# A change to a kernel

A Trainium2 kernel in Tile. Each change is traced through the code before it is run; then its result is given, and at the end why.

## The inputs

From the reference program:

~~~python
D_MODEL = 2048
BATCH = 1
SEQ = 128
DEPTH = 2
DEC_BATCH = 1
DEC_SEQ = 512
PAST_LEN = 128
GRID_W = 64
D_MIX = D_MODEL
H_A = 8
DK_A = 128
DV_A = 128
D_A = H_A * DV_A
CONV_K = 5
CHUNK = 64
H_B = 4
NOPE_B = 128
ROPE_B = 64
VD_B = 128
D_B = H_B * VD_B
Q_LORA = 384
KV_LORA = 256
Q_BLOCK = 128
ROPE_BASE = 10000.0
POOL_WINDOWS = (2, 4, 8, 16)
N_POOL = 4
D_C = D_MIX - D_A - D_B
GC = D_C // N_POOL
EPS = 1e-6
IN_SIZES = (D_A, D_A, D_A, D_A, 2 * H_A, 2 * H_A, Q_LORA, KV_LORA, ROPE_B, D_B, D_C, D_C)
IN_COLS = 4 * D_A + 4 * H_A + Q_LORA + KV_LORA + ROPE_B + D_B + 2 * D_C
F32 = jnp.float32
kernel_name = 'hybrid_deltanet_mla_pool_diffusion_step'
_drawn_inputs = setup_inputs
def setup_inputs(seed: int = 0) -> dict:
    key = jax.random.key(seed)
    ks = jax.random.split(key, 26)
    def nrm(k, shape, s):
        return s * jax.random.normal(k, shape, F32)
    dt = jnp.exp(jax.random.uniform(ks[12], (DEPTH, 2, H_A), F32, math.log(1e-3), math.log(1e-1)))
    return {
        'x_prompt': nrm(ks[0], (BATCH, SEQ, D_MODEL), 1.0),
        'x_sample': nrm(ks[1], (DEC_BATCH, DEC_SEQ, D_MODEL), 1.0),
        'cache_ckv': nrm(ks[2], (DEC_BATCH, DEPTH, PAST_LEN, KV_LORA), 1.0),
        'cache_kpe': nrm(ks[3], (DEC_BATCH, DEPTH, PAST_LEN, ROPE_B), 1.0),
        'state_delta_fwd': nrm(ks[4], (DEC_BATCH, DEPTH, H_A, DK_A, DV_A), 0.1),
        'state_delta_bwd': nrm(ks[5], (DEC_BATCH, DEPTH, H_A, DK_A, DV_A), 0.1),
        'c': nrm(ks[6], (DEC_BATCH, D_MODEL), 1.0),
        'c_ctx': nrm(ks[7], (D_MODEL,), 1.0),
        'w_ada': nrm(ks[8], (DEPTH, D_MODEL, 3 * D_MODEL), 0.5 * D_MODEL ** -0.5),
        'b_ada': nrm(ks[9], (DEPTH, 3 * D_MODEL), 0.02),
        'norm_pre': 1.0 + nrm(ks[10], (DEPTH, D_MODEL), 0.02),
        'norm_post': 1.0 + nrm(ks[11], (DEPTH, D_MODEL), 0.02),
        'w_in': nrm(ks[13], (DEPTH, D_MODEL, IN_COLS), D_MODEL ** -0.5),
        'conv_w': nrm(ks[14], (DEPTH, CONV_K, 3 * D_A), CONV_K ** -0.5),
        'a_log': jnp.log(jax.random.uniform(ks[15], (DEPTH, 2, H_A), F32, 1.0, 16.0)),
        'dt_bias': dt + jnp.log(-jnp.expm1(-dt)),
        'o_norm_a': 1.0 + nrm(ks[16], (DEPTH, DV_A), 0.02),
        'q_norm': 1.0 + nrm(ks[17], (DEPTH, Q_LORA), 0.02),
        'kv_norm': 1.0 + nrm(ks[18], (DEPTH, KV_LORA), 0.02),
        'w_uq': nrm(ks[19], (DEPTH, Q_LORA, H_B * (NOPE_B + ROPE_B)), Q_LORA ** -0.5),
        'w_ukv': nrm(ks[20], (DEPTH, KV_LORA, H_B * (NOPE_B + VD_B)), KV_LORA ** -0.5),
        'w_pool': nrm(ks[21], (DEPTH, N_POOL, GC, GC), GC ** -0.5),
        'pool_scale': 1.0 + nrm(ks[22], (DEPTH, D_C), 0.1),
        'w_out': nrm(ks[23], (DEPTH, D_MIX, D_MODEL), D_MIX ** -0.5),
    }
def setup_inputs(seed=0):
    import zlib
    import numpy as np
    out = dict(_drawn_inputs(seed))
    spreads = {}
    factors = {'cache_ckv': 7.607,
     'cache_kpe': 8.0,
     'state_delta_bwd': 2.734,
     'norm_post': 7.169,
     'o_norm_a': 8.0,
     'q_norm': 8.0,
     'kv_norm': 2.975,
     'pool_scale': 3.178}
    for name, (base, spread) in spreads.items():
        noise = np.random.default_rng([zlib.crc32(name.encode()), seed]).standard_normal(out[name].shape)
        drawn = base * np.exp(spread * noise) if base else spread * noise
        out[name] = __import__('jax').numpy.asarray(drawn.astype(out[name].dtype))
    for name, factor in factors.items():
        out[name] = (out[name] * factor).astype(out[name].dtype)
    return out
~~~

## The kernel

This version passes the check below. Parts that the changes do not touch are left out, as marked.

~~~python
import math
from contextlib import ExitStack
import concourse.bass as bass
import concourse.tile as tile
from concourse import mybir
F32 = mybir.dt.float32
F32R = mybir.dt.float32r
I32 = mybir.dt.int32
AF = mybir.ActivationFunctionType
ALU = mybir.AluOpType
AX = mybir.AxisListType
PSUM = bass.MemoryType.PSUM
# ... lines 13 to 15 left out
TP = 128
TS = 512
T = TP + TS
NT = 5
H = 8
HB = 4
EPS = 1e-6
HT = T // 2
MAGIC = 0x5F3759DF
C_QA, C_KA, C_VA, C_ZA = 0, 1024, 2048, 3072
C_BA = 4096
C_CQ = 4128
C_CKV = 4512
C_KPE = 4768
C_ZB = 4832
C_XC = 5344
C_ZC = 5856
KQW = 642
POOLW = 664
SM_SCALE = (128 + 64) ** -0.5
DK_EPS = 128 * EPS
def toff(t):
    return 0 if t == 0 else 2 + 128 * t
class Body:
# ... lines 40 to 45 left out
    def nm(self, s):
        self.n += 1
        return f"{s}_{self.lab}_{self.n}"
    def rsqrt(self, y, x, t):
        v = self.nc.vector
        v.tensor_scalar(t.bitcast(I32), x.bitcast(I32), 1, None, op0=ALU.arith_shift_right)
        v.tensor_scalar(y.bitcast(I32), t.bitcast(I32), -1, MAGIC, op0=ALU.mult, op1=ALU.add)
        for _ in range(3):
            v.tensor_tensor(t, y, y, op=ALU.mult)
            v.scalar_tensor_tensor(t, t, -0.5, x, op0=ALU.mult, op1=ALU.mult)
# ... lines 56 to 63 stand in the diff
        return self.accp.tile([128, 512], F32, tag="acc", name=self.nm("acc"))
    def dram(self, shape, nm):
        return self.drp.tile(shape, F32, name=self.nm(nm))
    def bcast_rows(self, ap2d, n):
        return ap2d.partition_broadcast(n)
    def main(self):
        tc, nc, a = self.tc, self.nc, self.a
        with ExitStack() as es:
            P = lambda *x, **k: es.enter_context(tc.tile_pool(*x, **k))
            self.cp = P(name="const", bufs=1)
            self.hhp = P(name="hh", bufs=32)
            self.wp = P(name="wp", bufs=1)
            self.smp = P(name="smp", bufs=2)
            self.drp = P(name="drp", bufs=1, space=bass.MemoryType.DRAM)
            self.adp = P(name="adp", bufs=1)
            self.consts()
            with tc.tile_pool(name="xy0", bufs=5) as self.xyp, tc.tile_pool(name="psA", bufs=2, space=PSUM) as self.psp:
                with tc.tile_pool(name="ad0", bufs=3) as adx:
                    self.ada_start(adx)
                self.load_x0()
                with tc.tile_pool(name="hst", bufs=2) as self.stp:
                    self.h_phase(0)
            for l in range(DEPTH):
                self.phase_a(l)
                with tc.tile_pool(name=f"xy{l+1}", bufs=5) as self.xyp:
                    self.phase_b(l)
                    if l + 1 < DEPTH:
                        with tc.tile_pool(name=f"psH{l}", bufs=2, space=PSUM) as self.psp, tc.tile_pool(name=f"hst{l}", bufs=2) as self.stp:
                            self.h_phase(l + 1)
    def consts(self):
# ... lines 94 to 96 left out
        self.ident = cs[:, 0:128]
# ... lines 98 to 106 left out
        self.misc = self.cp.tile([128, 20], F32, name="misc")
# ... lines 108 to 115 left out
        with self.tc.tile_pool(name="cst", bufs=2) as st, self.tc.tile_pool(name="cps", bufs=2, space=PSUM) as pp:
# ... lines 117 to 135 left out
            th = st.tile([32, 128], F32, tag="th", name=self.nm("th"))
# ... lines 137 to 142 left out
    def ada_start(self, adx):
        nc, a = self.nc, self.a
        for s in range(8):
            p = self.psp.tile([128, 512], F32, tag="ad", name=self.nm("pad"))
# ... lines 147 to 155 left out
    def ada_block(self, l, b):
        nc, a = self.nc, self.a
        W = 256
        self.lab = f"ada{l}b{b}"
        ac = self.adp.tile([128, 2, W], F32, tag="ac", name=self.nm("ac"), bufs=1)
        for kc in range(8):
            w = self.adp.tile([128, 2, W], F32, tag="w", name=self.nm("adw"), bufs=2)
            nc.sync.dma_start(w, a["w_ada"][l, kc * 256:(kc + 1) * 256, b * W:(b + 1) * W].rearrange("(k p) n -> p k n", p=128))
            for k in range(2):
                kk = kc * 2 + k
                for v in range(2):
                    if kk == 0:
# ... lines 168 to 174 stand in the diff
        nc.sync.dma_start(self.modd[l][:, b * W:(b + 1) * W].unsqueeze(0), o)
    def load_x0(self):
        nc, a = self.nc, self.a
        self.xt = []
        for t in range(NT):
            x = self.xyp.tile([128, D], F32, tag="xy", name=self.nm("xy"))
            nc.sync.dma_start(x, a["x_prompt"][0] if t == 0 else a["x_sample"][0, (t - 1) * 128:t * 128, :])
            self.xt.append(x)
    def h_phase(self, l):
# ... lines 184 to 190 left out
        p = self.psp.tile([128, 512], F32, tag="hp", name=self.nm("hp"))
        nc.tensor.transpose(p[:, :112], r, self.ident[:112, :112])
# ... lines 193 to 206 left out
        rs = self.stp.tile([128, NT], F32, tag="rs", name=self.nm("rs"))
        tt = self.stp.tile([128, NT], F32, tag="tt", name=self.nm("tt"))
# ... lines 209 to 214 left out
        for k in range(NK):
# ... lines 216 to 222 left out
            hf = self.stp.tile([128, T], F32, tag="hf", name=self.nm("hf"))
            nc.vector.tensor_scalar(hf[:, :TP], pb[:, (k % 4) * 128:(k % 4 + 1) * 128], acl[:, 0, k:k + 1], bc[:, 0, k:k + 1], op0=ALU.mult, op1=ALU.add)
            nc.vector.tensor_scalar(hf[:, TP:], pa, acl[:, 1, k:k + 1], bc[:, 1, k:k + 1], op0=ALU.mult, op1=ALU.add)
            hi, lo = self.split_tok(hf)
            self.hh.append(hi)
            self.hl.append(lo)
    def split_tok(self, hf):
        nc = self.nc
        hi = self.hhp.tile([128, T], F32R, tag="hh", name=self.nm("hi"))
        lo = self.hhp.tile([128, T], F32R, tag="hh", name=self.nm("lo"))
        nc.scalar.activation(hi, hf, AF.Copy)
        nc.gpsimd.tensor_tensor(lo, hf, hi.bitcast(F32), op=ALU.subtract)
        return hi, lo
    def wsplit(self, raw):
        nc = self.nc
        hi = self.wp.tile([128, 512], F32R, tag="whi", name=self.nm("whi"), bufs=3)
        lo = self.wp.tile([128, 512], F32R, tag="wlo", name=self.nm("wlo"), bufs=3)
        nc.scalar.activation(hi, raw, AF.Copy)
        nc.gpsimd.tensor_tensor(lo, raw, hi.bitcast(F32), op=ALU.subtract)
        return hi, lo
    def win(self, l, srcs):
        nc, a = self.nc, self.a
        M = sum(n for _, n in srcs)
        pp = [self.acc(), self.acc()]
        for kc in range(2):
            raw = self.wp.tile([128, 8, 128], F32, tag="raw", name=self.nm("raw"), bufs=2)
            o = 0
            for c0, n in srcs:
                nc.sync.dma_start(raw[:, :, o:o + n], a["w_in"][l, kc * 1024:(kc + 1) * 1024, c0:c0 + n].rearrange("(k p) m -> p k m", p=128))
                o += n
            if M < 128:
                nc.gpsimd.memset(raw[:, :, M:128], 0.0)
            for q in range(2):
                hi, lo = self.wsplit(raw[:, q * 4:(q + 1) * 4, :].rearrange("p k m -> p (k m)"))
                for hf in range(2):
                    sl = slice(hf * HT, (hf + 1) * HT)
                    for k in range(4):
                        kk = kc * 8 + q * 4 + k
                        wh, wl = hi[:, k * 128:(k + 1) * 128], lo[:, k * 128:(k + 1) * 128]
                        ph = pp[hf][:, :HT]
                        nc.tensor.matmul(ph, wh, self.hh[kk][:, sl], start=(kk == 0), stop=False)
# ... lines 264 to 278 stand in the diff
        pp = self.win(l, [(c0, 128)])
        cp = self.cpads[self.ncp % len(self.cpads)]
        self.ncp += 1
        nc.scalar.activation(cp[:, 2:130], pp[0][:, 0:128], AF.Copy)
        nc.scalar.activation(cp[:, 132:324], pp[0][:, 128:HT], AF.Copy)
        nc.scalar.activation(cp[:, 324:644], pp[1][:, :HT], AF.Copy)
        ac = self.comp.tile([128, KQW], F32, tag="ac", name=self.nm("ac"), bufs=1)
        w = lambda t: self.cw[:, l, t * 24 + ci:t * 24 + ci + 1]
# ... lines 287 to 338 stand in the diff
        self.lab = f"gate{l}"
        pp = self.win(l, [(C_KPE, 64), (C_BA, 32)])
        gk = self.mp.tile([96, T], F32, tag="mq", name=self.nm("gk"), bufs=2)
        for hf in range(2):
            nc.scalar.activation(gk[:, hf * HT:(hf + 1) * HT], pp[hf][:96, :HT], AF.Copy)
        p = self.ps()
        pv = p[:, :480].rearrange("p (t c) -> p t c", t=NT)
        for t in range(NT):
            nc.tensor.transpose(pv[:, t], gk[:, t * 128:(t + 1) * 128], self.ident[:96, :96])
        gt = self.mp.tile([128, NT, 96], F32, name=self.nm("gt"))
        nc.scalar.activation(gt, pv, AF.Copy)
        self.gt = gt
        nc.sync.dma_start(a["new_kpe"][0, l], gt[:, 0, 0:64])
        self.gcp = self.comp
        G = lambda s: self.comp.tile([128, 16, NT], F32, name=self.nm(s))
        self.BT, self.NGC, self.EGC, self.EGL, self.EKG = G("BT"), G("NGC"), G("EGC"), G("EGL"), G("EKG")
        S = lambda s: self.mp.tile([128, NT, 16], F32, tag="gs", name=self.nm(s), bufs=6)
        e = S("e")
        nc.scalar.activation(e, gt[:, :, 64:80], AF.Exp, scale=-1.0)
        nc.vector.tensor_scalar(e, e, 1.0, None, op0=ALU.add)
        nc.vector.reciprocal(self.BT.rearrange("p c t -> p t c"), e)
        u = S("u")
        nc.vector.tensor_tensor(u, gt[:, :, 80:96], self.dtb[:, l].unsqueeze(1).to_broadcast([128, NT, 16]), op=ALU.add)
# ... lines 362 to 389 left out
        self.gcd = self.dram([2, 80, 128], "gcd")
        for i, src in enumerate((gc, self.EGC)):
# ... lines 392 to 396 left out
    def mla(self, l):
        nc, a, mp = self.nc, self.a, self.mp
# ... lines 399 to 401 left out
        for k in range(3):
            nc.sync.dma_start(wr[:, k], a["w_uq"][l, k * 128:(k + 1) * 128].rearrange("p (h c) -> p h c", h=HB)[:, :, 128:192])
            nc.gpsimd.tensor_scalar(wr[:, k], wr[:, k], self.misc[:, 2 + 3 * l + k:3 + 3 * l + k], 0.0, op0=ALU.mult, op1=ALU.add)
            pp = self.win(l, [(C_CQ + k * 128, 128)])
# ... lines 406 to 416 left out
        tt = self.small([128, NT], "tt")
# ... lines 418 to 422 left out
        for k in range(2):
            pp = self.win(l, [(C_CKV + k * 128, 128)])
# ... lines 425 to 480 left out
        for g0, g1 in ((0, 4), (4, 6)):
# ... lines 482 to 493 left out
        for pr in range(2):
# ... lines 495 to 499 left out
        for hd in range(HB):
            pr, hs = hd // 2, 64 * (hd % 2)
            wq = mp.tile([128, 3, 128], F32, tag="wq", name=self.nm("wq"), bufs=1)
            nc.sync.dma_start(wq, a["w_uq"][l, :, hd * 192:hd * 192 + 128].rearrange("(k p) c -> p k c", p=128))
            for k in range(3):
                nc.gpsimd.tensor_scalar(wq[:, k], wq[:, k], self.misc[:, 2 + 3 * l + k:3 + 3 * l + k], 0.0, op0=ALU.mult, op1=ALU.add)
            wk = mp.tile([128, 2, 256], F32, tag="wk", name=self.nm("wk"), bufs=2)
            nc.sync.dma_start(wk, a["w_ukv"][l, :, hd * 256:(hd + 1) * 256].rearrange("(k p) c -> p k c", p=128))
            qn = mp.tile([128, T], F32, tag="mq", name=self.nm("qn"), bufs=2)
            for hf in range(2):
                p = self.ps()
                for k in range(3):
                    nc.tensor.matmul(p[:, :HT], wq[:, k], cqT[:, k, hf * HT:(hf + 1) * HT], start=(k == 0), stop=(k == 2))
                nc.scalar.activation(qn[:, hf * HT:(hf + 1) * HT], p[:, :HT], AF.Copy)
            kn = mp.tile([128, T + 128], F32, tag="kn", name=self.nm("kn"), bufs=1)
            for hf in range(2):
                p = self.ps()
                for k in range(2):
                    nc.tensor.matmul(p[:, :384], wk[:, k, 0:128], ckv[:, k, hf * 384:(hf + 1) * 384], start=(k == 0), stop=(k == 1))
                nc.scalar.activation(kn[:, hf * 384:(hf + 1) * 384], p[:, :384], AF.Copy)
            v = mp.tile([128, 6, 128], F32, tag="v", name=self.nm("v"), bufs=1)
            for g0, g1 in ((0, 4), (4, 6)):
                p = self.ps()
                for t in range(g0, g1):
# ... lines 524 to 531 stand in the diff
                k0 = 0 if t == 0 else 128
                p = self.ps2()
                parts = [(0, 128)] if t == 0 else [(0, 320), (320, 320)]
                for b, (o, n) in enumerate(parts):
                    nc.tensor.matmul(p[:, b, :n], qn[:, qc], kn[:, k0 + o:k0 + o + n], start=True, stop=False)
                    nc.tensor.matmul(p[:, b, :n], qpT[hs:hs + 64, pr, qc], kpT.rearrange("p t c -> p (t c)")[hs:hs + 64, k0 + o:k0 + o + n], start=False, stop=True)
                nb, n = len(parts), parts[0][1]
                pv = p[:, 0:nb, 0:n]
                mx = self.small([128, 1], "mx")
                sm = self.small([128, 1], "smx")
                nc.vector.tensor_reduce(mx, pv, axis=AX.XY if nb > 1 else AX.XY, op=ALU.max)
                nc.vector.tensor_tensor(mx, mx, nsrq[:, t:t + 1], op=ALU.mult)
                pe = mp.tile([128, T], F32, tag="pe", name=self.nm("pe"), bufs=2)
                pev = pe[:, :nk * 128]
                nc.scalar.activation(pev.rearrange("p (b n) -> p b n", b=nb), pv, AF.Exp, bias=mx, scale=srq[:, t:t + 1], accum_out=sm)
                nc.vector.reciprocal(sm, sm)
                nc.vector.tensor_scalar(pev, pev, sm, None, op0=ALU.mult)
                pt = self.ps2()
                for kt in range(nk):
                    nc.tensor.transpose(pt[:, kt // 4, (kt % 4) * 128:(kt % 4 + 1) * 128], pev[:, kt * 128:(kt + 1) * 128], self.ident)
                pts = mp.tile([128, 5, 128], F32, tag="pts", name=self.nm("pts"), bufs=1)
                n0 = min(nk, 4)
                nc.scalar.activation(pts[:, 0:n0].rearrange("p t c -> p (t c)"), pt[:, 0, 0:n0 * 128], AF.Copy)
                if nk > 4:
                    nc.vector.tensor_copy(pts[:, 4], pt[:, 1, 0:128])
# ... lines 557 to 564 stand in the diff
        nc.gpsimd.memset(self.XT, 0.0)
        self.XA = self.dp.tile([128, NT, 64], F32, name=self.nm("XA"))
        nc.gpsimd.memset(self.XA, 0.0)
    def delta(self, l, h, ins):
        nc, a, dp = self.nc, self.a, self.dp
        v = nc.vector
# ... lines 571 to 630 stand in the diff
        tmp = dp.tile([NP, 256], F32, tag="tmp", name=self.nm("tmp"), bufs=1)
        nc.scalar.dma_start(Tt.rearrange("p j i -> p (j i)"), sd[0].rearrange("a (b j) i -> (a b) (j i)", b=4))
        nc.scalar.dma_start(X.rearrange("p j i -> p (j i)"), a["eyes"])
        for j in range(31):
            n, m = 31 - j, j + 1
            tv = tmp[:, :n * m].rearrange("p (n m) -> p n m", n=n)
            sh = [NP, n, m]
            v.tensor_tensor(tv, Tt[:, j, j + 1:32].unsqueeze(2).to_broadcast(sh), X[:, j, 0:m].unsqueeze(1).to_broadcast(sh), op=ALU.mult)
            v.tensor_tensor(X[:, j + 1:32, 0:m], X[:, j + 1:32, 0:m], tv, op=ALU.add)
# ... lines 640 to 650 stand in the diff
            nc.scalar.dma_start(XTf[q, :, q], sd[1].rearrange("a p c -> p a c")[q])
        Xn = dp.tile([128, 10, 32], F32, tag="Xn", name=self.nm("Xn"), bufs=1)
        nc.scalar.dma_start(Xn, sd[2].rearrange("a p c -> p a c"))
# ... lines 654 to 698 stand in the diff
            for t in range(NT):
                nc.tensor.matmul(p5v[A2, t], T2[C2, t], XT[C2, d, t, C2], start=True, stop=True)
        for d in range(2):
            C2, A2 = HH[1 - d], HH[d]
            if d:
# ... lines 704 to 783 stand in the diff
        pp = self.win(l, [(C_XC + g * 128, 128)])
        W = POOLW
        xp = self.dp.tile([128, W], F32, tag="qg", name=self.nm("xp"), bufs=2)
        for x0, x1 in ((0, 8), (136, 144), (656, 664)):
            nc.gpsimd.memset(xp[:, x0:x1], 0.0)
        nc.scalar.activation(xp[:, 8:136], pp[0][:, 0:128], AF.Copy)
        nc.scalar.activation(xp[:, 144:144 + HT - 128], pp[0][:, 128:HT], AF.Copy)
# ... lines 791 to 797 stand in the diff
            if win == 1:
                l0, h0 = lo + 1, hi
                i0, i1 = cur[:, l0 - 1:h0 - 1], cur[:, l0:h0]
            else:
                s = win // 2
                l0, h0 = lo + s, hi - s
                i0, i1 = cur[:, l0 - s:h0 - s], cur[:, l0 + s:h0 + s]
            nc.gpsimd.tensor_tensor(dst[:, l0:h0], i0, i1, op=ALU.add)
            cur, lo, hi = dst, l0, h0
            win *= 2
        for b0, n in ((8, 128), (144, 512)):
            nc.vector.tensor_tensor(cur[:, b0:b0 + 8], cur[:, b0:b0 + 8], self.edge[:, g, 0:8], op=ALU.mult)
            nc.vector.tensor_tensor(cur[:, b0 + n - 8:b0 + n], cur[:, b0 + n - 8:b0 + n], self.edge[:, g, 8:16], op=ALU.mult)
# ... lines 811 to 823 stand in the diff
            P = lambda *x, **k: es.enter_context(tc.tile_pool(*x, **k))
            self.lab = f"out{l}"
            bp = P(name=f"bp{l}", bufs=1)
            yps = P(name=f"yps{l}", bufs=7, space=PSUM)
            gr = bp.tile([32, 3, 128], F32, name=self.nm("gr"))
            for v in range(2):
                q = slice(16 * v, 16 * v + 16)
# ... lines 831 to 833 left out
            nc.vector.tensor_tensor(gr[:, 0], gr[:, 0], gr[:, 1], op=ALU.add)
# ... lines 835 to 838 left out
            for v in range(2):
                g = bp.tile([128, D], F32, name=self.nm("G"))
                nc.sync.dma_start(g, gd[v].partition_broadcast(128))
                G.append(g)
            oh, ol = [], []
            for k in range(NK):
                of = bp.tile([128, T], F32, tag="of", name=self.nm("of"), bufs=2)
                nc.sync.dma_start(of, self.od[k])
                hi, lo = self.split_tok(of)
# ... lines 848 to 851 left out
            for n in range(4):
                ns = slice(n * 512, (n + 1) * 512)
                yp = [yps.tile([128, 512], F32, tag="y", name=self.nm("yp")) for _ in range(NT)]
                for kc in range(8):
                    raw = self.wp.tile([128, 2, 512], F32, tag="raw", name=self.nm("raw"), bufs=2)
                    nc.sync.dma_start(raw, a["w_out"][l, kc * 256:(kc + 1) * 256, ns].rearrange("(k p) n -> p k n", p=128))
                    for k in range(2):
                        kk = kc * 2 + k
                        hi, lo = self.wsplit(raw[:, k])
# ... lines 861 to 869 left out
            z, rs, tt = (bp.tile([128, NT], F32, name=self.nm(x)) for x in ("z", "rs", "tt"))
# ... lines 871 to 873 left out
            for t in range(NT):
                xr = bp.tile([128, D], F32, tag="xr", name=self.nm("xr"), bufs=2)
                if l == 0:
                    src = a["x_prompt"][0] if t == 0 else a["x_sample"][0, (t - 1) * 128:t * 128, :]
                else:
                    src = self.x1d[t * 128:(t + 1) * 128, :]
                nc.sync.dma_start(xr, src)
                nc.vector.scalar_tensor_tensor(self.xt[t], self.xt[t], rs[:, t:t + 1], xr, op0=ALU.mult, op1=ALU.add)
                if l + 1 < DEPTH:
                    dst = self.x1d[t * 128:(t + 1) * 128, :]
                else:
                    dst = a["y_prompt"][0] if t == 0 else a["y_sample"][0, (t - 1) * 128:t * 128, :]
                nc.sync.dma_start(dst, self.xt[t])
def const_arrays():
# ... lines 888 to 899 left out
    for g, w in enumerate((2, 4, 8, 16)):
        lo = w // 2
        hi = w - 1 - lo
# ... lines 903 to 928 left out
~~~

## The check

Each version is built for the chip and then run in the instruction-level simulator with its race detector on. The run must end, and the outputs must be finite and agree with the reference within bounds. A version can fail by a data race, a semaphore race, a deadlock, NaN or inf, wrong values, a read of memory that it has not written, or a refusal by the build. The simulator fills memory that was never written with NaN and refuses most reads of bytes that still belong to an earlier tile. Tile gives a tile its slot at its first write; tiles of one tag take their slots in the order in which the code first writes them, while other ready work may be reordered; a deadlock over slots is found when the kernel is built. The race detector takes semaphore waits and drains, with what follows from them, as order. Queue order serves between TensorE's matmuls and transposes, except in the row-tile case below; on another engine it does not order a compute instruction's write after an earlier compute instruction's read, whatever the distance. It also counts as data races, when nothing orders them, two engines on one PSUM bank and 32-partition quadrant, reads included; two matmuls from different row tiles of one tiling mode into one bank and quadrant; and two Pool instructions in which different Q7 cores both read or both write the same 16 partitions, the cores being counted from each operand's start partition. A wait on an engine's compute instruction covers its earlier compute instructions. Most reads of SBUF or PSUM bytes last written under another tensor's name are refused, padding included.

## Change 1, to the kernel above

~~~diff
--- before.py
+++ after.py
@@ -56,8 +56,8 @@
             v.scalar_tensor_tensor(y, t, 1.5, y, op0=ALU.add, op1=ALU.mult)
     def small(self, shape, nm="sm", bufs=None):
         return self.smp.tile(shape, F32, tag=f"{nm}{'x'.join(map(str, shape[1:]))}", name=self.nm(nm))
-    def ps(self, w=512):
-        return self.psp.tile([128, 512], F32, tag="ps", name=self.nm("ps"))
+    def ps(self, tag="ps"):
+        return self.psp.tile([128, 512], F32, tag=tag, name=self.nm(tag), bufs=self.psb[tag])
     def ps2(self):
         return self.psp.tile([128, 2, 512], F32, tag="ps2", name=self.nm("ps2"), bufs=1)
     def acc(self):
@@ -168,7 +168,7 @@
                         nc.vector.tensor_scalar(ac[:, v], w[:, k], self.ccol[:, kk, v:v + 1], None, op0=ALU.mult)
                     else:
                         nc.vector.scalar_tensor_tensor(ac[:, v], w[:, k], self.ccol[:, kk, v:v + 1], ac[:, v], op0=ALU.mult, op1=ALU.add)
-        p = self.ps()
+        p = self.adps.tile([128, 512], F32, tag="adp", name=self.nm("adp"))
         nc.tensor.matmul(p[:1, :], self.ones[:, 0:1], ac.rearrange("p v n -> p (v n)"), start=True, stop=True)
         o = ac[0:1]
         nc.vector.tensor_copy(o.rearrange("p v n -> p (v n)"), p[:1, :])
@@ -264,15 +264,14 @@
                         nc.tensor.matmul(ph, wh, self.hl[kk][:, sl], start=False, stop=False)
                         nc.tensor.matmul(ph, wl, self.hh[kk][:, sl], start=False, stop=(kk == NK - 1))
         return pp
-    def silu_gate(self, l, c0, tag, bufs):
+    def silu_gate(self, l, c0):
         nc = self.nc
         pp = self.win(l, [(c0, 128)])
-        th = self.comp.tile([128, KQW], F32, tag="thc", name=self.nm("th"), bufs=1)
-        sz = self.comp.tile([128, T], F32, tag=tag, name=self.nm("sz"), bufs=bufs)
+        sz = self.comp.tile([128, T], F32, tag="sza", name=self.nm("sz"), bufs=2)
         for hf in range(2):
             sl = slice(hf * HT, (hf + 1) * HT)
-            nc.scalar.activation(th[:, sl], pp[hf][:, :HT], AF.Tanh, scale=0.5)
-            nc.vector.scalar_tensor_tensor(sz[:, sl], th[:, sl], 1.0, pp[hf][:, :HT], op0=ALU.add, op1=ALU.mult)
+            nc.scalar.activation(sz[:, sl], pp[hf][:, :HT], AF.Tanh, scale=0.5)
+            nc.vector.scalar_tensor_tensor(sz[:, sl], sz[:, sl], 1.0, pp[hf][:, :HT], op0=ALU.add, op1=ALU.mult)
         return sz
     def conv_tile(self, l, c0, ci, out):
         nc = self.nc
@@ -287,52 +286,51 @@
         nc.vector.tensor_scalar(ac, cp[:, 0:KQW], w(0), None, op0=ALU.mult)
         for t in range(1, 5):
             nc.vector.scalar_tensor_tensor(ac, cp[:, t:t + KQW], w(t), ac, op0=ALU.mult, op1=ALU.add)
-        th = self.comp.tile([128, KQW], F32, tag="thc", name=self.nm("thc"), bufs=1)
-        nc.scalar.activation(th, ac, AF.Tanh, scale=0.5)
-        nc.vector.scalar_tensor_tensor(out, th, 1.0, ac, op0=ALU.add, op1=ALU.mult)
+        nc.scalar.activation(out, ac, AF.Tanh, scale=0.5)
+        nc.vector.scalar_tensor_tensor(out, out, 1.0, ac, op0=ALU.add, op1=ALU.mult)
     def phase_a(self, l):
         tc, nc, a = self.tc, self.nc, self.a
         self.od = [self.dram([128, T], "od") for _ in range(NK)]
         with ExitStack() as es:
             P = lambda *x, **k: es.enter_context(tc.tile_pool(*x, **k))
             self.comp = P(name=f"com{l}", bufs=1)
-            self.psp = P(name=f"psp{l}", bufs=3, space=PSUM)
-            self.accp = P(name=f"accp{l}", bufs=3, space=PSUM)
+            self.accp = P(name=f"accp{l}", bufs=2 if l == 0 else 3, space=PSUM)
+            if l == 0:
+                self.adps = P(name="adps", bufs=1, space=PSUM)
             self.cpads = []
             self.ncp = 0
-            for i in range(2):
+            for i in range(1):
                 c = self.comp.tile([128, 646], F32, name=self.nm("cpad"))
                 for x0, x1 in ((0, 2), (130, 132), (644, 646)):
                     nc.gpsimd.memset(c[:, x0:x1], 0.0)
                 self.cpads.append(c)
-            with tc.tile_pool(name=f"mla{l}", bufs=1) as self.mp:
+            with tc.tile_pool(name=f"mla{l}", bufs=1) as self.mp, tc.tile_pool(name=f"psm{l}", bufs=3, space=PSUM) as self.psp:
+                self.psb = {"ps": 3}
                 self.gates(l)
                 self.mla(l)
-                kq0 = self.head_in(l, 0)
-            with tc.tile_pool(name=f"dl{l}", bufs=1) as self.dp:
+                nxt = self.head_in(l, 0)
+            with tc.tile_pool(name=f"dl{l}", bufs=1) as self.dp, tc.tile_pool(name=f"psd{l}", bufs=1, space=PSUM) as self.psp:
+                self.psb = {"pr": 1, "lv": 1, "rc": 2, "o": 1}
                 self.delta_init(l)
-                nxt = kq0
-                nb = 0
-                lo, hi = (16, 24) if l == 0 else (0, 0)
-                blocks = [(0, b) for b in range(16, 24)] + [(1, b) for b in range(24)] if l == 0 else []
                 for h in range(H):
                     self.delta(l, h, nxt)
                     if h + 1 < H:
                         nxt = self.head_in(l, h + 1)
-                    n1 = len(blocks) * (h + 1) // H
-                    for i in range(nb, n1):
-                        self.ada_block(*blocks[i])
-                    nb = n1
                 for g in range(4):
                     self.pool_group(l, g)
+                if l == 0:
+                    for b in range(16, 24):
+                        self.ada_block(0, b)
+                    for b in range(24):
+                        self.ada_block(1, b)
     def head_in(self, l, h):
         self.lab = f"in{l}h{h}"
         kq = self.comp.tile([128, 2, KQW], F32, tag="kq", name=self.nm("kq"), bufs=2)
         vT = self.comp.tile([128, KQW], F32, tag="vT", name=self.nm("vT"), bufs=1)
         self.conv_tile(l, C_KA + h * 128, 8 + h, kq[:, 0])
+        self.conv_tile(l, C_QA + h * 128, h, kq[:, 1])
         self.conv_tile(l, C_VA + h * 128, 16 + h, vT)
-        self.conv_tile(l, C_QA + h * 128, h, kq[:, 1])
-        sza = self.silu_gate(l, C_ZA + h * 128, "sza", 2)
+        sza = self.silu_gate(l, C_ZA + h * 128)
         return kq, vT, sza
     def gates(self, l):
         nc, a = self.nc, self.a
@@ -524,8 +522,7 @@
                     for k in range(2):
                         nc.tensor.matmul(p[:, (t - g0) * 128:(t - g0 + 1) * 128], ckv[:, k, t * 128:(t + 1) * 128], wk[:, k, 128:256], start=(k == 0), stop=(k == 1))
                 nc.vector.tensor_copy(v[:, g0:g1].rearrange("p t c -> p (t c)"), p[:, :(g1 - g0) * 128])
-            szb = self.silu_gate(l, C_ZB + hd * 128, "sza", 2)
-            ob = self.comp.tile([128, T], F32, tag="oT", name=self.nm("ob"), bufs=1)
+            szb = self.silu_gate(l, C_ZB + hd * 128)
             for t in range(NT):
                 qc = slice(t * 128, (t + 1) * 128)
                 nk = 1 if t == 0 else 5
@@ -557,8 +554,8 @@
                 po = self.ps()
                 for kt in range(nk):
                     nc.tensor.matmul(po[:, :128], v[:, k0 // 128 + kt], pts[:, kt], start=(kt == 0), stop=(kt == nk - 1))
-                nc.vector.scalar_tensor_tensor(ob[:, qc], po[:, :128], 0.5, szb[:, qc], op0=ALU.mult, op1=ALU.mult)
-            nc.sync.dma_start(self.od[8 + hd], ob)
+                nc.vector.scalar_tensor_tensor(szb[:, qc], po[:, :128], 0.5, szb[:, qc], op0=ALU.mult, op1=ALU.mult)
+            nc.sync.dma_start(self.od[8 + hd], szb)
     def delta_init(self, l):
         nc = self.nc
         self.XT = self.dp.tile([128, 2, NT, 128], F32, name=self.nm("XT"))
@@ -571,60 +568,62 @@
         kq, vT, sza = ins
         self.lab = f"d{l}h{h}"
         ident = self.ident
-        ktok = dp.tile([128, NT, 128], F32, tag="ktok", name=self.nm("ktok"), bufs=1)
-        vn = dp.tile([128, NT, 128], F32, tag="vn", name=self.nm("vn"), bufs=1)
-        ss = self.small([128, 2, NT], "ss")
-        for which, src in ((0, kq[:, 0]), (1, vT), (2, kq[:, 1])):
-            for g0, g1 in ((0, 4), (4, 5)):
-                p = self.ps()
-                for t in range(g0, g1):
-                    nc.tensor.transpose(p[:, (t - g0) * 128:(t - g0 + 1) * 128], src[:, toff(t):toff(t) + 128], ident)
-                if which != 1:
-                    for t in range(g0, g1):
-                        j = dp.tile([128, 128], F32, tag="dj", name=self.nm("dj"), bufs=1)
-                        nc.scalar.activation(j, p[:, (t - g0) * 128:(t - g0 + 1) * 128], AF.Square, accum_out=ss[:, which // 2, t:t + 1])
-                if which != 2:
-                    dst = (ktok if which == 0 else vn)[:, g0:g1].rearrange("p t c -> p (t c)")
-                    nc.scalar.activation(dst, p[:, :(g1 - g0) * 128], AF.Copy)
-        z, rs, tt, n05, iz, eo = (self.small([128, NT], x) for x in ("z", "rs", "tt", "n05", "iz", "eo"))
-        v.tensor_scalar(z, ss[:, 0], 4 * EPS, None, op0=ALU.add)
-        self.rsqrt(rs, z, tt)
-        v.scalar_tensor_tensor(n05, z, 0.5, rs, op0=ALU.mult, op1=ALU.mult)
-        v.tensor_tensor(iz, rs, rs, op=ALU.mult)
-        bneg, kgs = self.small([128, 2, NT], "bneg"), self.small([128, 2, NT], "kgs")
-        dh = lambda g: g.rearrange("p (d h) t -> p d h t", d=2)[:, :, h, :]
-        v.scalar_tensor_tensor(bneg, iz.unsqueeze(1).to_broadcast([128, 2, NT]), -1.0, dh(self.BT), op0=ALU.mult, op1=ALU.mult)
-        v.tensor_tensor(kgs, bneg, dh(self.EKG), op=ALU.mult)
-        v.tensor_scalar(eo, ss[:, 1], 4 * EPS, DK_EPS, op0=ALU.add, op1=ALU.mult)
-        nc.gpsimd.tensor_tensor(vn, vn, n05.unsqueeze(2).to_broadcast([128, NT, 128]), op=ALU.mult)
         E = []
         for d in range(2):
-            e = dp.tile([128, POOLW], F32, tag="E", name=self.nm("E"), bufs=2)[:, :T].rearrange("p (t c) -> p t c", t=NT)
+            e = dp.tile([128, POOLW], F32, tag="E", name=self.nm("E"), bufs=4)[:, :T].rearrange("p (t c) -> p t c", t=NT)
             nc.scalar.dma_start(e.rearrange("p t c -> p (t c)"), self.gcd[0].rearrange("(d h t) c -> d h (t c)", d=2, h=8)[d, h].partition_broadcast(128))
             for t in range(NT):
                 v.scalar_tensor_tensor(e[:, t], e[:, t], self.NGC[:, d * 8 + h, t:t + 1], self.mask[d], op0=ALU.add, op1=ALU.add)
             nc.scalar.activation(e, e, AF.Exp)
             E.append(e)
-        M = dp.tile([128, 2, NT, 128], F32, tag="M", name=self.nm("M"), bufs=1)
-        At = dp.tile([128, 2, NT, 128], F32, tag="At", name=self.nm("At"), bufs=2)
-        for t in range(NT):
-            p = self.ps()
+        ktok = dp.tile([128, NT, 128], F32, tag="ktok", name=self.nm("ktok"), bufs=2)
+        vn = dp.tile([128, NT, 128], F32, tag="vn", name=self.nm("vn"), bufs=2)
+        ss = self.small([128, 2, NT], "ss")
+        z, rs, tt, n05, iz, eo = (self.small([128, NT], x) for x in ("z", "rs", "tt", "n05", "iz", "eo"))
+        bneg, kgs = self.small([128, 2, NT], "bneg"), self.small([128, 2, NT], "kgs")
+        dh = lambda g: g.rearrange("p (d h) t -> p d h t", d=2)[:, :, h, :]
+        def to_tok(src, fn):
+            for g0, g1 in ((0, 4), (4, 5)):
+                p = self.ps("pr")
+                for t in range(g0, g1):
+                    nc.tensor.transpose(p[:, (t - g0) * 128:(t - g0 + 1) * 128], src[:, toff(t):toff(t) + 128], ident)
+                fn(p, g0, g1)
+        def sq(w):
+            def f(p, g0, g1):
+                for t in range(g0, g1):
+                    j = dp.tile([128, 128], F32, tag="dj", name=self.nm("dj"), bufs=1)
+                    nc.scalar.activation(j, p[:, (t - g0) * 128:(t - g0 + 1) * 128], AF.Square, accum_out=ss[:, w, t:t + 1])
+            return f
+        def cpy(dst):
+            def f(p, g0, g1):
+                nc.scalar.activation(dst[:, g0:g1].rearrange("p t c -> p (t c)"), p[:, :(g1 - g0) * 128], AF.Copy)
+            return f
+        def kf(p, g0, g1):
+            cpy(ktok)(p, g0, g1)
+            sq(0)(p, g0, g1)
+        to_tok(kq[:, 0], kf)
+        v.tensor_scalar(z, ss[:, 0], 4 * EPS, None, op0=ALU.add)
+        self.rsqrt(rs, z, tt)
+        v.scalar_tensor_tensor(n05, z, 0.5, rs, op0=ALU.mult, op1=ALU.mult)
+        v.tensor_tensor(iz, rs, rs, op=ALU.mult)
+        v.scalar_tensor_tensor(bneg, iz.unsqueeze(1).to_broadcast([128, 2, NT]), -1.0, dh(self.BT), op0=ALU.mult, op1=ALU.mult)
+        v.tensor_tensor(kgs, bneg, dh(self.EKG), op=ALU.mult)
+        At = [dp.tile([128, NT, 128], F32, tag="At", name=self.nm("At"), bufs=4) for _ in range(2)]
+        for t in range(NT):
+            p = self.ps("pr")
             o = toff(t)
             nc.tensor.matmul(p[:, :256], kq[:, 0, o:o + 128], kq[:, :, o:o + 128], start=True, stop=True)
             for d in range(2):
-                v.scalar_tensor_tensor(M[:, d, t], p[:, 0:128], bneg[:, d, t:t + 1], E[d][:, t], op0=ALU.mult, op1=ALU.mult)
-            for d in range(2):
-                v.scalar_tensor_tensor(At[:, d, t], p[:, 128:256], bneg[:, d, t:t + 1], E[d][:, t], op0=ALU.mult, op1=ALU.mult)
-        Mf = M.rearrange("p d t c -> p (d t) c")
+                v.scalar_tensor_tensor(At[d][:, t], p[:, 128:256], bneg[:, d, t:t + 1], E[d][:, t], op0=ALU.mult, op1=ALU.mult)
+                v.scalar_tensor_tensor(E[d][:, t], p[:, 0:128], bneg[:, d, t:t + 1], E[d][:, t], op0=ALU.mult, op1=ALU.mult)
+        M = E
         cd = dp.tile([128, 10, 32], F32, tag="cd", name=self.nm("cd"), bufs=1)
-        cdT = dp.tile([128, NT, 32], F32, tag="cdT", name=self.nm("cdT"), bufs=1)
         for b in range(4):
             q = slice(32 * b, 32 * b + 32)
-            nc.gpsimd.tensor_copy(cd[q], Mf[q, :, q])
-        v.transpose(cdT.rearrange("p t c -> p (t c)"), cd[:, 5:10].rearrange("p t c -> p (t c)"))
+            nc.scalar.activation(cd[q, 0:5], M[0][q, :, q], AF.Copy)
+            v.transpose(cd[q, 5:10], M[1][q, :, q])
         sd = self.drp.tile([3, 10, 128, 32], F32, tag="sd", name=self.nm("sd"), bufs=2)
-        nc.scalar.dma_start(sd[0, 0:5].rearrange("t p c -> p t c"), cd[:, 0:5])
-        nc.scalar.dma_start(sd[0, 5:10].rearrange("t p c -> p t c"), cdT)
+        nc.scalar.dma_start(sd[0].rearrange("t p c -> p t c"), cd)
         NP = 40
         Tt = dp.tile([NP, 32, 32], F32, tag="Tt", name=self.nm("Tt"), bufs=1)
         X = dp.tile([NP, 32, 32], F32, tag="X", name=self.nm("X"), bufs=1)
@@ -640,11 +639,27 @@
         v.tensor_copy(Tt.rearrange("p m i -> p i m"), X)
         av = lambda s, d: sd[s, 5 * d:5 * d + 5].rearrange("a (b j) i -> (a b) (j i)", b=4)
         fl = lambda x, d: x[20 * d:20 * d + 20].rearrange("p j i -> p (j i)")
-        nc.scalar.dma_start(av(1, 0), fl(Tt, 0))
         nc.scalar.dma_start(av(1, 1), fl(X, 1))
         nc.scalar.dma_start(av(2, 0), fl(X, 0))
+        nc.scalar.dma_start(av(1, 0), fl(Tt, 0))
         nc.scalar.dma_start(av(2, 1), fl(Tt, 1))
-        XT = self.XT
+        to_tok(vT, cpy(vn))
+        nc.gpsimd.tensor_tensor(vn, vn, n05.unsqueeze(2).to_broadcast([128, NT, 128]), op=ALU.mult)
+        to_tok(kq[:, 1], sq(1))
+        v.tensor_scalar(eo, ss[:, 1], 4 * EPS, DK_EPS, op0=ALU.add, op1=ALU.mult)
+        qg = []
+        for d in range(2):
+            g = dp.tile([128, POOLW], F32, tag="qg", name=self.nm("qg"), bufs=2)[:, :T]
+            nc.scalar.dma_start(g, self.gcd[1].rearrange("(d h t) c -> d h (t c)", d=2, h=8)[d, h].partition_broadcast(128))
+            nc.gpsimd.tensor_tensor(g[:, 0:128], g[:, 0:128], kq[:, 1, 0:128], op=ALU.mult)
+            nc.gpsimd.tensor_tensor(g[:, 128:], g[:, 128:], kq[:, 1, 130:642], op=ALU.mult)
+            qg.append(g)
+        st = {}
+        for d in range(2):
+            s = dp.tile([128, 128], F32, tag="s", name=self.nm("s"), bufs=6)
+            nc.scalar.dma_start(s, a["state_delta_fwd" if d == 0 else "state_delta_bwd"][0, l, h])
+            st[d] = s
+        XT, XA = self.XT, self.XA
         XTf = XT.rearrange("p d t c -> p (d t) c")
         for b in range(4):
             q = slice(32 * b, 32 * b + 32)
@@ -654,45 +669,42 @@
         for b in range(4):
             q = slice(32 * b, 32 * b + 32)
             d0 = 5 * (b // 2)
-            nc.scalar.dma_start(self.XA[q, :, 32 * (b % 2):32 * (b % 2) + 32], sd[2, d0:d0 + 5].rearrange("a p c -> p a c")[q])
+            nc.scalar.dma_start(XA[q, :, 32 * (b % 2):32 * (b % 2) + 32], sd[2, d0:d0 + 5].rearrange("a p c -> p a c")[q])
         B = [slice(32 * b, 32 * b + 32) for b in range(4)]
         pairs = [[(0, 1), (2, 3)], [(1, 0), (3, 2)]]
-        p1 = self.ps()
-        p1v = p1[:, :160].rearrange("p (t c) -> p t c", t=NT)
+        HH = [slice(0, 64), slice(64, 128)]
+        p1 = self.ps("lv")
+        vw = lambda i: p1[:, 160 * i:160 * (i + 1)].rearrange("p (t c) -> p t c", t=NT)
+        p1v, p2v, p3v = vw(0), vw(1), vw(2)
         for d in range(2):
             for t in range(NT):
                 for A, C in pairs[d]:
-                    nc.tensor.matmul(p1v[B[C], t], M[B[A], d, t, B[C]], Xn[B[A], 5 * d + t], start=True, stop=True)
+                    nc.tensor.matmul(p1v[B[C], t], M[d][B[A], t, B[C]], Xn[B[A], 5 * d + t], start=True, stop=True)
         T1 = dp.tile([128, NT, 32], F32, tag="T1", name=self.nm("T1"), bufs=1)
         v.tensor_copy(T1, p1v)
-        p2 = self.ps()
-        p3 = self.ps()
-        p2v = p2[:, :160].rearrange("p (t c) -> p t c", t=NT)
-        p3v = p3[:, :160].rearrange("p (t c) -> p t c", t=NT)
         for d in range(2):
             A, C = pairs[d][d]
             for t in range(NT):
                 nc.tensor.matmul(p2v[B[C], t], XT[B[C], d, t, B[C]], T1[B[C], t], start=True, stop=True)
+        for d in range(2):
             for A, C in pairs[d]:
                 for t in range(NT):
                     nc.tensor.matmul(p3v[B[A], t], T1[B[C], t], XT[B[C], d, t, B[C]], start=True, stop=True)
-        XA = self.XA
         for d in range(2):
             A, C = pairs[d][d]
             nc.scalar.activation(XA[B[C], :, 32 * (A % 2):32 * (A % 2) + 32], p2v[B[C]], AF.Copy)
         for d in range(2):
             for A, C in pairs[d]:
                 v.tensor_copy(XT[B[A], d, :, B[C]], p3v[B[A]])
-        p4 = self.ps()
+        p4 = self.ps("lv")
         p4v = p4[:, :320].rearrange("p (t c) -> p t c", t=NT)
-        HH = [slice(0, 64), slice(64, 128)]
         for d in range(2):
             C2, A2 = HH[1 - d], HH[d]
             for t in range(NT):
-                nc.tensor.matmul(p4v[C2, t], M[A2, d, t, C2], XA[A2, t], start=True, stop=True)
+                nc.tensor.matmul(p4v[C2, t], M[d][A2, t, C2], XA[A2, t], start=True, stop=True)
         T2 = dp.tile([128, NT, 64], F32, tag="T2", name=self.nm("T2"), bufs=1)
         nc.scalar.activation(T2, p4v, AF.Copy)
-        p5 = self.ps()
+        p5 = self.ps("lv")
         p5v = p5[:, :320].rearrange("p (t c) -> p t c", t=NT)
         for d in range(2):
             C2, A2 = HH[1 - d], HH[d]
@@ -704,80 +716,72 @@
                 nc.scalar.activation(XT[A2, d, :, C2], p5v[A2], AF.Copy)
             else:
                 v.tensor_copy(XT[A2, d, :, C2], p5v[A2])
-        qg = []
-        for d in range(2):
-            g = dp.tile([128, POOLW], F32, tag="qg", name=self.nm("qg"), bufs=2)[:, :T]
-            nc.scalar.dma_start(g, self.gcd[1].rearrange("(d h t) c -> d h (t c)", d=2, h=8)[d, h].partition_broadcast(128))
-            nc.gpsimd.tensor_tensor(g[:, 0:128], g[:, 0:128], kq[:, 1, 0:128], op=ALU.mult)
-            nc.gpsimd.tensor_tensor(g[:, 128:], g[:, 128:], kq[:, 1, 130:642], op=ALU.mult)
-            qg.append(g)
-        Z = dp.tile([128, 2, NT, 128], F32, tag="Z", name=self.nm("Z"), bufs=1)
-        st = {}
-        for d in range(2):
-            s = dp.tile([128, 128], F32, tag="s", name=self.nm("s"), bufs=9)
-            nc.scalar.dma_start(s, a["state_delta_fwd" if d == 0 else "state_delta_bwd"][0, l, h])
-            st[d, 1 if d == 0 else 4] = s
+        rc = [self.ps("rc") for _ in range(2)]
+        po = self.ps("o")
+        Z = {}
+        mo = self.small([128, NT], "mo")
+        nmm = 0
         for step in range(NT):
             for d in range(2):
                 t = 0 if step == 0 else (step if d == 0 else 5 - step)
                 hd = d * 8 + h
                 o = toff(t)
+                ks, zz, su = (rc[d][:, 128 * i:128 * (i + 1)] for i in range(3))
                 rv = dp.tile([128, 128], F32, tag="rv", name=self.nm("rv"), bufs=2)
                 if t == 0:
                     nc.scalar.activation(rv, vn[:, 0], AF.Copy, scale=-1.0)
                 else:
-                    p = self.ps()
-                    nc.tensor.matmul(p[:, :128], kq[:, 0, o:o + 128], st[d, t], start=True, stop=True)
-                    v.scalar_tensor_tensor(rv, p[:, :128], self.EGC[:, hd, t:t + 1], vn[:, t], op0=ALU.mult, op1=ALU.subtract)
-                pz = self.ps()
-                nc.tensor.matmul(pz[:, :128], XT[:, d, t], rv, start=True, stop=True)
-                nc.scalar.activation(Z[:, d, t], pz[:, :128], AF.Copy)
-                if step == NT - 1:
-                    continue
-                kg = dp.tile([128, 128], F32, tag="kg", name=self.nm("kg"), bufs=2)
-                nc.gpsimd.tensor_scalar(kg, ktok[:, t], kgs[:, d, t:t + 1], 0.0, op0=ALU.mult, op1=ALU.add)
-                pu = self.ps()
-                nc.tensor.matmul(pu[:, :128], kg, Z[:, d, t], start=True, stop=True)
-                sn = dp.tile([128, 128], F32, tag="s", name=self.nm("s"), bufs=9)
-                if t == 0:
-                    nc.scalar.activation(sn, pu[:, :128], AF.Copy)
-                    nc.sync.dma_start(a["new_state_fwd" if d == 0 else "new_state_bwd"][0, l, h], sn)
-                else:
-                    v.scalar_tensor_tensor(sn, st[d, t], self.EGL[:, hd, t:t + 1], pu[:, :128], op0=ALU.mult, op1=ALU.add)
-                    st[d, t + 1 if d == 0 else t - 1] = sn
-        pos = []
-        mo = self.small([128, NT], "mo")
-        for g0, g1 in ((0, 1), (1, 5)):
-            p = self.ps()
-            for t in range(g0, g1):
-                pt = p[:, (t - g0) * 128:(t - g0 + 1) * 128]
-                mms = []
+                    nc.tensor.matmul(ks, kq[:, 0, o:o + 128], st[d], start=True, stop=True)
+                    v.scalar_tensor_tensor(rv, ks, self.EGC[:, hd, t:t + 1], vn[:, t], op0=ALU.mult, op1=ALU.subtract)
+                nc.tensor.matmul(zz, XT[:, d, t], rv, start=True, stop=True)
+                Zt = dp.tile([128, 128], F32, tag="Z", name=self.nm("Z"), bufs=4)
+                nc.scalar.activation(Zt, zz, AF.Copy)
+                Z[d] = Zt
+                sn = None
+                if step < NT - 1:
+                    kg = dp.tile([128, 128], F32, tag="kg", name=self.nm("kg"), bufs=2)
+                    nc.gpsimd.tensor_scalar(kg, ktok[:, t], kgs[:, d, t:t + 1], 0.0, op0=ALU.mult, op1=ALU.add)
+                    nc.tensor.matmul(su, kg, Zt, start=True, stop=True)
+                    sn = dp.tile([128, 128], F32, tag="s", name=self.nm("s"), bufs=6)
+                    if t == 0:
+                        nc.scalar.activation(sn, su, AF.Copy)
+                        nc.sync.dma_start(a["new_state_fwd" if d == 0 else "new_state_bwd"][0, l, h], sn)
+                    else:
+                        v.scalar_tensor_tensor(sn, st[d], self.EGL[:, hd, t:t + 1], su, op0=ALU.mult, op1=ALU.add)
+                if t > 0:
+                    pt = po[:, (t - 1) * 128:t * 128]
+                    nc.tensor.matmul(pt, qg[d][:, t * 128:(t + 1) * 128], st[d], start=(nmm == 0), stop=False)
+                    nc.tensor.matmul(pt, At[d][:, t], Zt, start=False, stop=(nmm == 14))
+                    nmm += 2
+                    if sn is not None:
+                        st[d] = sn
+            if step == 0:
+                pt0 = rc[0][:, 384:512]
                 for d in range(2):
-                    if t > 0:
-                        mms.append((qg[d][:, t * 128:(t + 1) * 128], st[d, t]))
-                    mms.append((At[:, d, t], Z[:, d, t]))
-                for i, (x, y) in enumerate(mms):
-                    nc.tensor.matmul(pt, x, y, start=(i == 0), stop=(i == len(mms) - 1))
+                    nc.tensor.matmul(pt0, At[d][:, 0], Z[d], start=(d == 0), stop=(d == 1))
+                otok = dp.tile([128, POOLW], F32, tag="ot", name=self.nm("otok"), bufs=1)[:, :T].rearrange("p (t c) -> p t c", t=NT)
                 j = dp.tile([128, 128], F32, tag="dj", name=self.nm("dj"), bufs=1)
-                nc.scalar.activation(j, pt, AF.Square, accum_out=mo[:, t:t + 1])
-                pos.append(pt)
-        ro = self.small([128, NT], "ro")
+                nc.scalar.activation(j, pt0, AF.Square, accum_out=mo[:, 0:1])
+                v.tensor_copy(otok[:, 0], pt0)
+        for t in range(1, NT):
+            j = dp.tile([128, 128], F32, tag="dj", name=self.nm("dj"), bufs=1)
+            nc.scalar.activation(j, po[:, (t - 1) * 128:t * 128], AF.Square, accum_out=mo[:, t:t + 1])
+        v.tensor_copy(otok[:, 1:5].rearrange("p t c -> p (t c)"), po)
+        ro, tt2 = self.small([128, NT], "ro"), self.small([128, NT], "tt2")
         v.scalar_tensor_tensor(mo, mo, 1.0 / 128, eo, op0=ALU.mult, op1=ALU.add)
-        self.rsqrt(ro, mo, tt)
-        otok = dp.tile([128, POOLW], F32, tag="qg", name=self.nm("otok"), bufs=2)[:, :T].rearrange("p (t c) -> p t c", t=NT)
+        self.rsqrt(ro, mo, tt2)
         for t in range(NT):
             if t % 2:
-                nc.scalar.activation(otok[:, t], pos[t], AF.Copy, scale=ro[:, t:t + 1])
+                nc.scalar.activation(otok[:, t], otok[:, t], AF.Copy, scale=ro[:, t:t + 1])
             else:
-                v.tensor_scalar(otok[:, t], pos[t], ro[:, t:t + 1], None, op0=ALU.mult)
-        oT = self.comp.tile([128, T], F32, tag="oT", name=self.nm("oT"), bufs=1)
+                v.tensor_scalar(otok[:, t], otok[:, t], ro[:, t:t + 1], None, op0=ALU.mult)
         for g0, g1 in ((0, 4), (4, 5)):
-            p = self.ps()
+            p = self.ps("o")
             for t in range(g0, g1):
                 nc.tensor.transpose(p[:, (t - g0) * 128:(t - g0 + 1) * 128], otok[:, t], ident)
             sl = slice(g0 * 128, g1 * 128)
-            v.scalar_tensor_tensor(oT[:, sl], p[:, :(g1 - g0) * 128], self.misc[:, l:l + 1], sza[:, sl], op0=ALU.mult, op1=ALU.mult)
-        nc.sync.dma_start(self.od[h], oT)
+            v.scalar_tensor_tensor(sza[:, sl], p[:, :(g1 - g0) * 128], self.misc[:, l:l + 1], sza[:, sl], op0=ALU.mult, op1=ALU.mult)
+        nc.sync.dma_start(self.od[h], sza)
     def pool_group(self, l, g):
         nc, a = self.nc, self.a
         self.lab = f"pool{l}g{g}"
@@ -791,7 +795,7 @@
         nc.scalar.activation(xp[:, 144 + HT - 128:656], pp[1][:, :HT], AF.Copy)
         cur = xp
         lo, hi = 0, W
-        sb = [self.dp.tile([128, W], F32, tag="E", name=self.nm("psm"), bufs=2) for _ in range(2)]
+        sb = [self.dp.tile([128, W], F32, tag="E", name=self.nm("psm"), bufs=4) for _ in range(2)]
         win = 1
         for lev in range(g + 1):
             dst = sb[lev % 2]
@@ -811,13 +815,12 @@
         nc.vector.scalar_tensor_tensor(cur[:, 8:656], cur[:, 8:656], 1.0 / win, xp[:, 8:656], op0=ALU.mult, op1=ALU.subtract)
         wg = self.dp.tile([128, 128], F32, tag="kg", name=self.nm("wg"), bufs=2)
         nc.sync.dma_start(wg, a["w_pool"][l, g])
-        szc = self.silu_gate(l, C_ZC + g * 128, "sza", 2)
-        oc = self.comp.tile([128, T], F32, tag="oT", name=self.nm("oc"), bufs=1)
+        szc = self.silu_gate(l, C_ZC + g * 128)
         for (b0, n, o0) in ((8, 128, 0), (144, 512, 128)):
-            p = self.ps()
+            p = self.ps("pr")
             nc.tensor.matmul(p[:, :n], wg, cur[:, b0:b0 + n], start=True, stop=True)
-            nc.vector.scalar_tensor_tensor(oc[:, o0:o0 + n], p[:, :n], self.misc[:, 12 + 4 * l + g:13 + 4 * l + g], szc[:, o0:o0 + n], op0=ALU.mult, op1=ALU.mult)
-        nc.sync.dma_start(self.od[12 + g], oc)
+            nc.vector.scalar_tensor_tensor(szc[:, o0:o0 + n], p[:, :n], self.misc[:, 12 + 4 * l + g:13 + 4 * l + g], szc[:, o0:o0 + n], op0=ALU.mult, op1=ALU.mult)
+        nc.sync.dma_start(self.od[12 + g], szc)
     def phase_b(self, l):
         tc, nc, a = self.tc, self.nc, self.a
         with ExitStack() as es:
~~~

### Trace

1. Hunks.
- `ps(tag)`: bufs from `self.psb[tag]`.
- `ada_block`: PSUM tile from new pool `adps`.
- `silu_gate`, `conv_tile`: `thc` dropped, tanh written in place into `sz` / `out`.
- `phase_a`: `accp` 2 banks (l=0) or 3, `adps` 1, `psm`/`psd` pools, one `cpad`, ada blocks after the pool groups.
- `head_in`: order K, Q, V.
- `mla`: result into `szb`, `oT` dropped.
- `delta` front: E bufs 4 and reused as M, At split with bufs 4, `ktok`/`vn` bufs 2, `cd` filled by ACT and DVE transpose.
- `delta` middle: vn moved down, qg and st moved up; `p1v`, `p2v`, `p3v` share one "lv" tile.
- `delta` recurrence: `rc`, `po`, `Z` bufs 4, `s` bufs 6, `otok` tag "ot", result into `sza`.
- `pool_group`: E bufs 4, "pr", result into `szc`.

2. PSUM banks, of 8. For l=0 in mla: accp 2 + adps 1 + ps 3 + ps2 2 = 8. In delta: 2 + 1 + pr 1 + lv 1 + rc 2 + o 1 = 8. For l=1: 3 + 5 = 8 in both. `win` takes two acc tiles at once, so 2 slots suffice. `gates` and `mla` call `ps()` while `psb = {"ps": 3}` is set. The count fits exactly.

3. SBUF. `dl` gains E +2×2656 B, ktok and vn +2×2560 B, ot +2656 B = 13088 B. It loses M 5120 B, Z 5120−2048 = 3072 B, s 3×512 = 1536 B, cdT 640 B = 10368 B. At stays 10240 B. `com` loses thc, oT and one cpad, about 7.7 KB. The net total shrinks.

4. Tag "sza", bufs 2. Does a first write wait on a later reader? `head_in(l,0)` writes its sza after the four `szb` tiles, each released by its `od` DMA. Head h+1's sza takes the second slot while head h's is live. `szc` for g=0 needs head 6's slot, freed by `dma_start(self.od[h], sza)`. No cycle arises.

5. Single `cpad` and in-place tanh. The pads are memset once; each conv rewrites columns 2:130 and 132:644 of the same tile, tracked as write-after-read. `out` is written by ACT before DVE reads it. `vT` with bufs 1 is now read later in `delta`, but `head_in(h+1)` writes it after that in code order.

6. `cd`. ACT copies `M[0][q, :, q]`, shape [32,5,32], from start partitions 0, 32, 64, 96. DVE transposes [32,5,32] as 32×32 blocks, the same block-wise effect that the old code had on the flattened `cd[:, 5:10]`. All of `cd` is written before the `sd[0]` DMA. E[d][:, t] is read for At first and overwritten with M second, in that order on one tile.

7. The shared "lv" bank. `p1v` is columns 0:160, `p2v` 160:320, `p3v` 320:480, all in one bank. The row tile of a matmul is its operands' start partition, the quadrant its output's start partition.
- p1, d=0: row 0→quadrant 1, row 2→quadrant 3. d=1: row 1→quadrant 0, row 3→quadrant 2.
- p2, d=0: `pairs[0][0]` = (0,1), row 1→quadrant 1. d=1: `pairs[1][1]` = (3,2), row 2→quadrant 2.
- p3, d=0: row 1→quadrant 0, row 3→quadrant 2. d=1: row 0→quadrant 1, row 2→quadrant 3.

Within p1 each quadrant has one row tile. p2 and p3 read T1, written by `v.tensor_copy(T1, p1v)`, which waited on all p1 matmuls; p1 against p2 and p3 is closed by that copy.

8. Is p2 ordered against p3? Quadrant 1 is written by p2 from row tile 1 and by p3 d=1 from row tile 0. Quadrant 2 is written by p2 d=1 from row tile 2 and by p3 d=0 from row tile 3. All are 32×32 matmuls, one tiling mode. Before, `p2 = self.ps()` and `p3 = self.ps()` were two live tiles in separate banks. Now both sit in `p1`. p3's inputs are T1 and XT quarter blocks from the DMAs, none produced from p2. The XA copy out of `p2v` is traced after all p3 matmuls, so no wait through ACT falls between them. Tile gives two TensorE writes queue order only. The Trainium skill, page PSUM — Partial Sum Buffer, states that two TensorE writes from different row tiles into one bank and quadrant collide and need software synchronisation. The last p2 matmul (row 2, quadrant 2, t=4) is followed after five matmuls by p3's (2,3) group from row 3 into quadrant 2, with no semaphore between. This is a bank conflict, met in head 0 of layer 0 whichever way the two groups are ordered.

9. Readers of that bank. ACT reads `p2v[B[C]]` and DVE reads `p3v[B[A]]` in quadrants 1 and 2; these are different engines on one tile, which Tile serialises per bank. p4 and p5 take the single "lv" slot in turn: p4 after the XA/XT copies, p5 after `activation(T2, p4v)`. p4: row half 0→partitions 64:128, row half 1→0:64, distinct quadrants.

10. Recurrence. `ks`, `zz`, `su` are single start=True groups in `rc[d]`; each start clears bits only, and each is read before reuse. `pt0` at step 0: start on d=0, accumulate d=1, with no other rc[0] matmul between. `po`: only nmm=0 has start=True. Step 1 writes t=1 and t=4 with cleared bits, which overwrite; step 4 adds d=0 onto t=4 and d=1 onto t=1. Pairs run nmm 0..14, so the last At matmul carries stop. `st[d]` is read before being replaced, and at t=0 it is kept as the loaded state, matching the old indexing. Tag "s": 2 loaded, 2 at step 0, 6 at steps 1–3, never more than about four live against 6 slots. Tag "o": `po` is released by the Square reads and `tensor_copy(otok[:, 1:5], po)` before the transposes. `otok` is fully written before scaling.

11. Tag "qg", bufs 2: `otok` has left it; `xp` follows head 7's release. The ada blocks write `modd` before `phase_b` reads it; the reading lines are left out.

12. Weighing. Space, slots and accumulation flags close in steps 2–6 and 10. Step 8 holds on every schedule: p2 and p3 matmuls from different row tiles write one bank and quadrant with only queue order. The forecast is a data race in the first `delta` call.

Verdict before the run: it fails with a data race (chance of passing: 17 in 100).

### Result

The version failed with a data race.

~~~text
PsumBankConflict: PSUM bank conflict (core 0): PE WRITE(lv_d0h0_665_3679) and the earlier PE WRITE(lv_d0h0_665_3679) both use PSUM bank 4, partitions 64-95, and nothing orders them: the earlier instruction is PE instruction #2406 and engine PE is only synchronized with PE instructions through #2394. PSUM collision: two Tensor Engine matmuls from different row tiles (stationary operands at SBUF partitions 64 and 96, tiling mode 32x32) write the same PSUM bank quadrant (partitions 64-95 and 64-95) without ordering. The PE array runs different row tiles of one tiling mode concurrently; on trn2 this is NRT error 1004 (PSUM_COLLISION) at 4 or more fp32 columns per matmul and silently wrong sums at 1-2 columns.
Prior Instruction I-3711 :  PE Matmult out=[dt.float32@lv_d0h0_665_3679_set+33056:[[512, 32], [1, 32]]] in=[dt.float32@T1_d0h0_666_3700_set+10368:[[160, 32], [1, 32]], dt.float32@XT_in0h0_617_3448_set+83136:[[1280, 32], [1, 32]]] start_tensor_calc=True stop_tensor_calc=True tile_size=(32, 32) tile_position=(64, 64) 
Current Instruction I-3717 :  PE Matmult wait:S[DMAHW1_49]>=336 out=[dt.float32@lv_d0h0_665_3679_set+33088:[[512, 32], [1, 32]]] in=[dt.float32@XT_in0h0_617_3448_set+122976:[[1280, 32], [1, 32]], dt.float32@T1_d0h0_666_3700_set+15360:[[160, 32], [1, 32]]] start_tensor_calc=True stop_tensor_calc=True tile_size=(32, 32) tile_position=(96, 64) 
~~~

## Trying a fix

Step 8 found it. I-3711 is p2's last d=1 matmul (stationary partition 64, column 288); I-3717 opens p3's (2,3) group (partition 96, column 320). Both write partitions 64-95 of bank 4, ordered only through #2394. p3 needs another bank; tag "rc" has one.

~~~diff
--- before.py
+++ after.py
@@ -676,5 +676,7 @@
         p1 = self.ps("lv")
         vw = lambda i: p1[:, 160 * i:160 * (i + 1)].rearrange("p (t c) -> p t c", t=NT)
-        p1v, p2v, p3v = vw(0), vw(1), vw(2)
+        p1v, p2v = vw(0), vw(1)
+        p3 = self.ps("rc")
+        p3v = p3[:, :160].rearrange("p (t c) -> p t c", t=NT)
         for d in range(2):
             for t in range(NT):
~~~

p2 and p3 then write different live banks, and inside either tile each quadrant has one row tile. The count stays at 8 banks. The next rc tiles reuse p3's slot after its copies into XT, which the recurrence needs anyway, so no cycle over slots appears. What remains is a later fault that the early stop hid, in the recurrence, the strided DVE transpose or layer 1; the trace found none there. Chance of passing: 80 in 100.

The patched version passed the check.

The pass confirms that separate banks for p2 and p3 end the reported conflict and that no later fault showed in the simulator; the patched version was not run on a chip. The patch cures the fault. The try's words "inside either tile each quadrant has one row tile" are false for the "lv" tile: p1 writes quadrant 1 from row tile 0 and quadrant 2 from row tile 3, and p2 writes them from row tiles 1 and 2. These pairs are safe because p2 reads T1, whose copy out of `p1v` waits for all p1 matmuls. It gives up a third of the shared "lv" tile, and p3 now shares two "rc" slots with the recurrence, which can delay its first write until an earlier head's tile is released. No other printed place needs mending.

## Why change 1 failed

The rule comes from the message and from the Trainium skill, page PSUM — Partial Sum Buffer: different row tiles of one tiling mode may not write one bank and quadrant unsynchronised, even in disjoint columns.

The kernel before the change had the same pairs, protected by `p2 = self.ps()` and `p3 = self.ps()`, two live tiles in separate banks.

A chip would be harmed when the two overlap: each matmul writes 32 fp32 columns, and the page gives error 1004 from 4 upward (not run).

The trace in hindsight. Step 8 decided it, down to the two groups and the five matmuls between them. Its phrase "with no semaphore between" holds in the sense that matters, that no semaphore orders the two: I-3717 does carry `wait:S[DMAHW1_49]>=336`, a DMA wait, likely for an XT fill, but it does not cover I-3711. The quadrant 1 collision of step 8 was not reached in the failing run; the patched version removes it too. The bank counts of step 2 and the sums of step 3 (13088 B, 10368 B) recount correctly. Step 6 leaned on the old code for the DVE transpose, and step 11 on left-out lines; the patched version keeps both and passes, which settles them for the simulator only.

To carry over. When a change packs the outputs of row-tiled matmuls into one PSUM bank, list each group's operand start partition against its output quadrants. Two different row tiles of one tiling mode that write one quadrant need separate banks, an explicit drain or a wait that covers the earlier matmul, as the T1 copy gives between p1 and p2.
